# A change to a kernel

A Trainium2 kernel in Tile. Each change is traced through the code before it is run; then its result is given, and at the end why.

## The inputs

From the reference program:

~~~python
D_MODEL = 1024
BATCH = 1
SEQ = 1024
DEPTH = 1
CTX_LEN = 256
GRID_W = 64
HG_HEADS = 4
HG_DK = 128
HG_DV = 128
HG_WIDTH = HG_HEADS * HG_DK
HG_CHUNK = 64
RG_WIDTH = 512
RG_BLOCKS = 8
RG_BLOCK = RG_WIDTH // RG_BLOCKS
RG_CONV = 4
RG_C = 8.0
MIX_WIDTH = HG_WIDTH + RG_WIDTH
IN_COLS = 5 * HG_WIDTH + 2 * RG_WIDTH
D_FF = -(-8 * D_MODEL // (3 * 256)) * 256
N_MOD = 6
EPS = 1e-6
kernel_name = 'hybrid_hgrn2_rglru_prefix_dit_block'
_drawn_inputs = setup_inputs
def setup_inputs(seed: int = 0) -> dict:
    key = jax.random.key(seed)
    ks = jax.random.split(key, 24)
    def nrm(k, shape, scale):
        return scale * jax.random.normal(k, shape, jnp.float32)
    a0 = jax.random.uniform(ks[16], (DEPTH, 2, RG_WIDTH), jnp.float32, 0.9, 0.999)
    s = a0 ** (1.0 / RG_C)
    return {
        'x': nrm(ks[0], (BATCH, SEQ, D_MODEL), 1.0),
        'c': nrm(ks[1], (BATCH, D_MODEL), 1.0),
        'ctx': nrm(ks[2], (BATCH, CTX_LEN, D_MODEL), 1.0),
        'c_ctx': nrm(ks[3], (D_MODEL,), 1.0),
        'w_mod': nrm(ks[4], (DEPTH, D_MODEL, N_MOD * D_MODEL), 0.5 * D_MODEL ** -0.5),
        'b_mod': nrm(ks[5], (DEPTH, N_MOD * D_MODEL), 0.02),
        'norm_g': 1.0 + nrm(ks[6], (DEPTH, 4, D_MODEL), 0.02),
        'w_in': nrm(ks[7], (DEPTH, D_MODEL, IN_COLS), D_MODEL ** -0.5),
        'hg_lb_logits': nrm(ks[8], (DEPTH, 2, HG_WIDTH), 1.0),
        'hg_gnorm': 1.0 + nrm(ks[9], (DEPTH, HG_DV), 0.02),
        'rg_conv_w': nrm(ks[10], (DEPTH, RG_CONV, RG_WIDTH), RG_CONV ** -0.5),
        'rg_conv_b': nrm(ks[11], (DEPTH, RG_WIDTH), 0.02),
        'rg_w_a': nrm(ks[12], (DEPTH, 2, RG_BLOCKS, RG_BLOCK, RG_BLOCK), RG_BLOCK ** -0.5),
        'rg_b_a': nrm(ks[13], (DEPTH, 2, RG_WIDTH), 0.02),
        'rg_w_x': nrm(ks[14], (DEPTH, 2, RG_BLOCKS, RG_BLOCK, RG_BLOCK), RG_BLOCK ** -0.5),
        'rg_b_x': nrm(ks[15], (DEPTH, 2, RG_WIDTH), 0.02),
        'rg_lambda': jnp.log(s) - jnp.log1p(-s),
        'w_out': nrm(ks[17], (DEPTH, MIX_WIDTH, D_MODEL), MIX_WIDTH ** -0.5),
        'w_ffn_gate': nrm(ks[18], (DEPTH, D_MODEL, D_FF), D_MODEL ** -0.5),
        'w_ffn_up': nrm(ks[19], (DEPTH, D_MODEL, D_FF), D_MODEL ** -0.5),
        'w_ffn_down': nrm(ks[20], (DEPTH, D_FF, D_MODEL), D_FF ** -0.5),
    }
def setup_inputs(seed=0):
    import zlib
    import numpy as np
    out = dict(_drawn_inputs(seed))
    spreads = {}
    factors = {'ctx': 3.455,
     'norm_g': 4.122,
     'hg_gnorm': 76.477,
     'rg_b_a': 105.462,
     'rg_b_x': 92.507,
     'rg_conv_b': 8.404,
     'c_ctx': 3.589}
    for name, (base, spread) in spreads.items():
        noise = np.random.default_rng([zlib.crc32(name.encode()), seed]).standard_normal(out[name].shape)
        drawn = base * np.exp(spread * noise) if base else spread * noise
        out[name] = jnp.asarray(drawn.astype(out[name].dtype))
    for name, factor in factors.items():
        out[name] = (out[name] * factor).astype(out[name].dtype)
    return out
~~~

## The kernel

This version passes the check below.

~~~python
from contextlib import ExitStack
import numpy as np
import concourse.bass as bass
import concourse.tile as tile
from concourse import mybir
from concourse._compat import with_exitstack
F32 = mybir.dt.float32
F32R = mybir.dt.float32r
U8 = mybir.dt.uint8
AF = mybir.ActivationFunctionType
ALU = mybir.AluOpType
PSUM = bass.MemoryType.PSUM
DRAM = bass.MemoryType.DRAM
P = 128
D = 1024
KD = D // P
SEQ = 1024
CTX = 256
T = SEQ + CTX
HW_ = 512
NH = 4
FF = 2816
KF = FF // P
EPS = 1e-6
NR = 77
LEVELS = (1, 2, 4, 8, 16, 32)
def level_masks():
    s = np.arange(P)[:, None]
    t = np.arange(P)[None, :]
    out = [s == t]
    for m in LEVELS:
        out.append((s // (2 * m) == t // (2 * m)) & (s // m != t // m))
    return np.concatenate([x.astype(np.float32) for x in out], axis=1)
def view(base, off, dims):
    return bass.AP(base.tensor, base.offset + off, [base.ap[0], *dims])
@with_exitstack
def block_kernel(ctx: ExitStack, tc: tile.TileContext, x, c, cx, c_ctx, w_mod, b_mod, norm_g, w_in, lb_logits, gnorm,
                 conv_w, conv_b, w_a, b_a, w_x, b_x, lam, w_out, w_g, w_u, w_d, identity, masks, out):
    nc = tc.nc
    V, S, G, PE, SP = nc.vector, nc.scalar, nc.gpsimd, nc.tensor, nc.sync
    const = ctx.enter_context(tc.tile_pool(name="const", bufs=1))
    dram = ctx.enter_context(tc.tile_pool(name="dram", bufs=1, space=DRAM))
    psm = ctx.enter_context(tc.tile_pool(name="psm", bufs=4, space=PSUM))
    psx = ctx.enter_context(tc.tile_pool(name="psx", bufs=4, space=PSUM))
    sm = ctx.enter_context(tc.tile_pool(name="sm", bufs=4))
    def ps_mm():
        return psm.tile([P, 512], F32, tag="mm", name="mm")
    def ps_x():
        return psx.tile([P, 512], F32, tag="px", name="px")
    OMG = ((0, 4), (4, 7), (7, 8))
    om_d = [[dram.tile([e - a, P, 512], F32, name=f"om_d{a}{b}") for b in range(2)] for a, e in OMG]
    g_d = [[dram.tile([P, 512], F32, name=f"g_d{n}_{j}") for j in range(KF // 2)] for n in range(7)]
    mod_d = [dram.tile([1, D], F32, name=f"mod_d{j}") for j in range(4)]
    x1_d = [dram.tile([P, D], F32, name=f"x1_d{i}") for i in range(8)]
    ident = const.tile([P, P], F32, name="ident")
    SP.dma_start(ident, identity)
    setup = ExitStack()
    tmp0 = setup.enter_context(tc.tile_pool(name="tmp0", bufs=1, side="right"))
    rowc = tmp0.tile([16, P], F32, name="rowc")
    SP.dma_start(rowc[0:8], c)
    SP.dma_start(rowc[8:16], c_ctx)
    rows = tmp0.tile([NR, P], F32, name="rows")
    r0 = 0
    offs, small = {}, []
    for name, src, n in (("lb", lb_logits, 8), ("cw", conv_w, 16), ("cb", conv_b, 4), ("ba", b_a, 8), ("bx", b_x, 8), ("lam", lam, 8),
                         ("gn", gnorm, 1), ("bm", b_mod[0:16], 16), ("g0", norm_g[0:8], 8)):
        small.append((rows[r0:r0 + n], src))
        offs[name] = r0
        r0 += n
    mask = const.tile([P, 7, P], U8, name="mask")
    neg_half = const.tile([P, 8], F32, name="neg_half")
    V.memset(neg_half, -0.5)
    ones = const.tile([P, 1], F32, name="ones")
    V.memset(ones, 1.0)
    zeros = const.tile([P, 1], F32, name="zeros")
    V.memset(zeros, 0.0)
    pt = ps_x()
    PE.transpose(pt[:, :16], rowc, ident[:16, :16])
    cc = const.tile([P, 16], F32, name="cc")
    cs = const.tile([P, 16], F32, name="cs")
    V.tensor_copy(cc, pt[:, :16])
    S.activation(cs, pt[:, :16], AF.Sigmoid)
    c2 = const.tile([P, KD, 2], F32, name="c2")
    V.tensor_mul(c2, cs.rearrange("p (v k) -> p k v", v=2), cc.rearrange("p (v k) -> p k v", v=2))
    c4 = const.tile([P, KD, 4], F32R, name="c4")
    S.activation(c4[:, :, 0:2], c2, AF.Copy)
    V.tensor_sub(c4[:, :, 2:4], c2, c4[:, :, 0:2].bitcast(F32))
    cols = const.tile([P, NR], F32, name="cols")
    def col(name, j, n=1):
        return cols[:, offs[name] + j:offs[name] + j + n]
    def view1(ap, j):
        return ap[8 * j:8 * j + 8].rearrange("(o a) p -> o (a p)", o=1)
    def rstd_from(sumsq, n, width):
        ms = sm.tile([P, 4], F32, tag="ms", name="ms")
        V.tensor_scalar(ms[:, :width], sumsq, 1.0 / n, EPS, op0=ALU.mult, op1=ALU.add)
        rs = sm.tile([P, 4], F32, tag="rs", name="rs")
        G.tensor_tensor(rs[:, :width], ms[:, :width], neg_half[:, :width], op=ALU.pow)
        return rs
    def split(hi, lo, src):
        S.activation(hi, src, AF.Copy)
        V.tensor_sub(lo, src, hi.bitcast(F32))
    def mm3(ps, lh, ll, rh, rl, first, last):
        PE.matmul(ps, lh, rh, start=first, stop=False)
        PE.matmul(ps, lh, rl, start=False, stop=False)
        PE.matmul(ps, ll, rh, start=False, stop=last)
    def pool(name, side="left"):
        return tc.tile_pool(name=name, bufs=1, side=side, reuse_waits="tile")
    ph1 = ExitStack()
    hpool = ph1.enter_context(pool("hpool"))
    wpool = ph1.enter_context(pool("wpool"))
    BL = ((0, 512), (512, 512), (1024, 256))
    hh = [hpool.tile([P, KD, n], F32R, name=f"hh{b}") for b, (_, n) in enumerate(BL)]
    hl = [hpool.tile([P, KD, n], F32R, name=f"hl{b}") for b, (_, n) in enumerate(BL)]
    prepped = {}
    def prep_w(c0):
        raw = wpool.tile([P, KD, P], F32, tag="raw", name="raw", bufs=2)
        SP.dma_start(raw, w_in[:, c0:c0 + P].rearrange("(k p) f -> p k f", p=P))
        hi = wpool.tile([P, KD, P], F32R, tag="whi", name="whi", bufs=2)
        lo = wpool.tile([P, KD, P], F32R, tag="wlo", name="wlo", bufs=2)
        split(hi, lo, raw)
        prepped[c0] = hi, lo
    def inproj(c0, blocks, evac):
        if c0 not in prepped:
            prep_w(c0)
        hi, lo = prepped.pop(c0)
        for b in blocks:
            n = BL[b][1]
            ps = ps_mm()
            for k in range(KD):
                mm3(ps[:, :n], hi[:, k, :], lo[:, k, :], hh[b][:, k, :], hl[b][:, k, :], k == 0, k == KD - 1)
            evac(b, ps[:, :n])
    with pool("st") as st:
        xt = {}
        def load_x(b):
            for i in range(4 * b, 4 * b + (4 if b < 2 else 2)):
                xt[i] = st.tile([P, D], F32, tag="xt", name="xt", bufs=6)
                SP.dma_start(xt[i], x[i * P:(i + 1) * P, :] if i < 8 else cx[(i - 8) * P:(i - 7) * P, :])
        def norm_x(b):
            for i in range(4 * b, 4 * b + (4 if b < 2 else 2)):
                ss = sm.tile([P, 1], F32, tag="ss", name="ss")
                jk = st.tile([P, D], F32, tag="jk", name="jk")
                S.activation(jk, xt[i], AF.Square, accum_out=ss)
                rs = rstd_from(ss, D, 1)
                V.tensor_scalar_mul(xt[i], xt[i], rs[:, 0:1])
        def turn(b, k):
            pt = ps_x()
            n = BL[b][1]
            for i in range(n // P):
                PE.transpose(pt[:, i * P:(i + 1) * P], xt[4 * b + i][:, k * P:(k + 1) * P], ident)
            return pt[:, :n]
        pm = [ps_mm() for _ in range(4)]
        wms = []
        def load_wm(k):
            wms.append(st.tile([P, 2, D], F32, tag="wm", name="wm", bufs=3))
            for n in range(2):
                SP.dma_start(wms[k][:, n, :], w_mod[k * P:(k + 1) * P, n * D:(n + 1) * D])
        with tc.manual_schedule(engines={nc.sync.engine}):
            load_wm(0)
            load_wm(1)
            load_x(0)
            for k in range(2, KD):
                load_wm(k)
                for dst, src in small[2 * k - 4:2 * k - 2]:
                    SP.dma_start(dst, src)
            prep_w(0)
            load_x(1)
            prep_w(HW_)
            load_x(2)
            mk = st.tile([P, 7 * P], F32, name="mk")
            SP.dma_start(mk, masks)
        for k in range(KD):
            for n in range(4):
                wh = st.tile([P, 512], F32R, tag="wmh", name="wmh", bufs=3)
                wl = st.tile([P, 512], F32R, tag="wml", name="wml", bufs=3)
                split(wh, wl, wms[k][:, n // 2, n % 2 * 512:(n % 2 + 1) * 512])
                for i, w in enumerate((wh, wl)):
                    PE.matmul(pm[n][:4, :], c4[:, k, :], w, start=(k == 0 and i == 0), stop=(k == KD - 1 and i == 1))
        norm_x(0)
        xa = st.tile([P, KD, 512], F32, name="xa")
        for k in range(KD):
            S.activation(xa[:, k, :], turn(0, k), AF.Copy)
        pt = ps_x()
        PE.transpose(pt[:, :NR], rows, ident[:NR, :NR])
        V.tensor_copy(cols, pt[:, :NR])
        la = const.tile([P, 8], F32, name="la")
        lg = const.tile([P, 8], F32, name="lg")
        ls = const.tile([P, 8], F32, name="ls")
        ls2 = const.tile([P, 8], F32, name="ls2")
        lp = const.tile([P, 8], F32, name="lp")
        S.activation(la, col("lam", 0, 8), AF.Abs)
        S.activation(lg, la, AF.Sigmoid, scale=-1.0)
        V.tensor_scalar(ls, lg, -1.0, 2.0, op0=ALU.mult, op1=ALU.add)
        V.reciprocal(ls, ls)
        V.tensor_mul(ls, ls, lg)
        V.tensor_mul(ls2, ls, ls)
        V.tensor_scalar_mul(lp, ls2, 1.0 / 17.0)
        for n in (15, 13, 11, 9, 7, 5, 3):
            V.scalar_tensor_tensor(lp, lp, 1.0 / n, ls2, op0=ALU.add, op1=ALU.mult)
        V.scalar_tensor_tensor(lp, lp, 1.0, ls, op0=ALU.add, op1=ALU.mult)
        V.tensor_scalar_min(la, col("lam", 0, 8), 0.0)
        V.scalar_tensor_tensor(la, lp, -2.0, la, op0=ALU.mult, op1=ALU.add)
        loga = const.tile([P, 8], F32, name="loga")
        nloga = const.tile([P, 8], F32, name="nloga")
        V.tensor_scalar_mul(loga, la, 8.0)
        V.tensor_scalar_mul(nloga, la, -8.0)
        lbe = const.tile([P, 8], F32, name="lbe")
        lbr = const.tile([P, 8], F32, name="lbr")
        lb = const.tile([P, 8], F32, name="lb")
        omlb = const.tile([P, 8], F32, name="omlb")
        V.tensor_sub(lbe, col("lb", 0, 8), col("lb", 0, 8))
        S.activation(lbe, lbe, AF.Exp)
        V.reciprocal(lbr, lbe)
        V.tensor_mul(lbe, lbe, lbr)
        V.tensor_sub(lb, lbe, lbe)
        V.tensor_scalar(omlb, lb, -1.0, 1.0, op0=ALU.mult, op1=ALU.add)
        mrow = st.tile([4, 2 * D], F32, name="mrow")
        for n in range(4):
            if n % 2:
                V.tensor_copy(mrow[:, n * 512:(n + 1) * 512], pm[n][:4, :])
            else:
                S.activation(mrow[:, n * 512:(n + 1) * 512], pm[n][:4, :], AF.Copy)
        pt = ps_x()
        for j in range(16):
            PE.transpose(pt[:, 4 * j:4 * j + 4], mrow[:, j * P:(j + 1) * P], ident[0:4, 0:4])
        mcol = st.tile([P, 16, 2], F32, name="mcol")
        ptv = pt[:, 0:64].rearrange("p (j h v) -> p j h v", h=2, v=2)
        V.tensor_copy(mcol, ptv[:, :, 1, :])
        V.tensor_add(mcol, mcol, ptv[:, :, 0, :])
        V.tensor_add(mcol, mcol, col("bm", 0, 16).unsqueeze(2).to_broadcast([P, 16, 2]))
        V.scalar_tensor_tensor(mcol[:, 8:16, :], mcol[:, 8:16, :], 1.0, col("g0", 0, 8).unsqueeze(2).to_broadcast([P, 8, 2]),
                               op0=ALU.add, op1=ALU.mult)
        for b in range(3):
            n = BL[b][1]
            v = b // 2
            if b:
                norm_x(b)
            for k in range(KD):
                src = turn(b, k) if b else xa[:, k, :]
                hf = st.tile([P, 512], F32, tag="hf", name="hf", bufs=3)
                S.activation(hh[b][:, k, :], src, AF.Identity, bias=mcol[:, k, v:v + 1], scale=mcol[:, 8 + k, v:v + 1])
                V.tensor_scalar(hf[:, :n], src, mcol[:, 8 + k, v:v + 1], mcol[:, k, v:v + 1], op0=ALU.mult, op1=ALU.add)
                V.tensor_sub(hl[b][:, k, :], hf[:, :n], hh[b][:, k, :].bitcast(F32))
        V.tensor_copy(mask.rearrange("p a b -> p (a b)"), mk)
    setup.close()
    cur = [None]
    def slot(tag, shape, bufs):
        return cur[0].tile(shape, F32, tag=tag, name=tag, bufs=bufs)
    def mod_rows():
        for j in range(4):
            for n in range(2):
                acc = slot("acc", [P, 512], 1)
                c0 = (2 + j) * D + n * 512
                for k in range(KD):
                    rw = ogp.tile([P, 4, P], F32, tag="on", name="on", bufs=2).rearrange("p a b -> p (a b)")
                    SP.dma_start(rw, w_mod[k * P:(k + 1) * P, c0:c0 + 512])
                    if k == 0:
                        V.tensor_scalar_mul(acc, rw, c2[:, k, 0:1])
                    else:
                        V.scalar_tensor_tensor(acc, rw, c2[:, k, 0:1], acc, op0=ALU.mult, op1=ALU.add)
                    yield
                yield
                ps = ps_x()
                PE.matmul(ps[0:1, :], ones, acc, start=True, stop=True)
                br, gr = (slot("kt", [P, 4, P], 2).rearrange("p a b -> p (a b)") for _ in range(2))
                SP.dma_start(br[0:1, :], view1(b_mod, 2 + j)[:, n * 512:(n + 1) * 512])
                V.tensor_add(br[0:1, :], br[0:1, :], ps[0:1, :])
                if j != 1:
                    SP.dma_start(gr[0:1, :], view1(norm_g, {0: 1, 2: 2, 3: 3}[j])[:, n * 512:(n + 1) * 512])
                    V.scalar_tensor_tensor(br[0:1, :], br[0:1, :], 1.0 if j == 2 else 0.0, gr[0:1, :], op0=ALU.add, op1=ALU.mult)
                SP.dma_start(mod_d[j][:, n * 512:(n + 1) * 512], br[0:1, :])
    steps = mod_rows()
    def mod_steps(n):
        for _ in range(n):
            next(steps, None)
    def rg_gates():
        bd = slot("bd", [P, 4, 4, P], 1)
        G.memset(bd, 0.0)
        for d in range(2):
            for w, src in ((0, w_a), (1, w_x)):
                for e in range(2):
                    SP.dma_start(bd[e * 64:(e + 1) * 64, :, 2 * d + w, e * 64:(e + 1) * 64],
                                 src[d].rearrange("(t e) i j -> e i t j", e=2)[e])
        return bd
    def rg_unit(t, bd):
        ul = slot("ul", [P, 16, 67], 1)
        uc = slot("uc", [P, 259], 1)
        G.memset(ul[:, :, 0:2], 0.0)
        G.memset(ul[:, :, 66:67], 0.0)
        G.memset(uc[:, 0:2], 0.0)
        G.memset(uc[:, 258:259], 0.0)
        def ev_u(b, ps):
            if b < 2:
                S.activation(ul[:, 8 * b:8 * b + 8, 2:66], ps.rearrange("p (r w) -> p r w", w=64), AF.Copy)
            else:
                S.activation(uc[:, 2:258], ps, AF.Copy)
        inproj(5 * HW_ + t * P, (0, 1, 2), ev_u)
        run_later()
        v = slot("v", [P, T], 2)
        vl = v[:, 0:SEQ].rearrange("p (r w) -> p r w", w=64)
        V.tensor_scalar(vl, ul[:, :, 0:64], col("cw", t), col("cb", t), op0=ALU.mult, op1=ALU.add)
        V.tensor_scalar(v[:, SEQ:], uc[:, 0:CTX], col("cw", t), col("cb", t), op0=ALU.mult, op1=ALU.add)
        for j in range(1, 4):
            V.scalar_tensor_tensor(vl, ul[:, :, j:j + 64], col("cw", 4 * j + t), vl, op0=ALU.mult, op1=ALU.add)
            V.scalar_tensor_tensor(v[:, SEQ:], uc[:, j:j + CTX], col("cw", 4 * j + t), v[:, SEQ:], op0=ALU.mult, op1=ALU.add)
        gg = slot("gg", [P, SEQ], 2)
        def ev_g(b, ps):
            t2 = slot("t2", [P, 512], 2)
            S.activation(t2, ps, AF.Square, scale=0.044715 ** 0.5)
            V.scalar_tensor_tensor(t2, t2, 1.0, ps, op0=ALU.add, op1=ALU.mult)
            S.activation(t2, t2, AF.Sigmoid, scale=2.0 * (2.0 / np.pi) ** 0.5)
            V.tensor_mul(gg[:, b * 512:(b + 1) * 512], t2, ps)
        inproj(5 * HW_ + 512 + t * P, (0, 1), ev_g)
        rr, xx, tt = [], [], []
        for d in range(2):
            r = slot("r", [P, T], 2)
            ii = slot("ii", [P, T], 2)
            for o, n in BL:
                for w, dst, bn in ((0, r, "ba"), (1, ii, "bx")):
                    ps = ps_x()
                    PE.matmul(ps[:, :n], bd[:, t, 2 * d + w, :], v[:, o:o + n], start=True, stop=True)
                    S.activation(dst[:, o:o + n], ps[:, :n], AF.Sigmoid, bias=col(bn, 4 * d + t))
            th = slot("th", [P, T], 2)
            j = 4 * d + t
            S.activation(th, r, AF.Tanh, scale=nloga[:, j:j + 1])
            V.tensor_mul(ii, ii, v)
            rr.append(r)
            xx.append(ii)
            tt.append(th)
        for d in range(2):
            j = 4 * d + t
            S.activation(rr[d], rr[d], AF.Exp, scale=loga[:, j:j + 1])
            a2 = slot("a2", [P, T], 1)
            V.tensor_mul(a2, rr[d], rr[d])
            V.scalar_tensor_tensor(tt[d], a2, 1.0, tt[d], op0=ALU.add, op1=ALU.mult)
        hs = []
        for d in range(2):
            S.activation(tt[d], tt[d], AF.Sqrt)
            V.tensor_mul(xx[d], xx[d], tt[d])
            v2 = xx[d]
            def fl(a, o, n):
                return view(a, o + n - 1, [(-1, n)]) if d else a[:, o:o + n]
            V.tensor_tensor_scan(fl(v2, SEQ, CTX), fl(rr[d], SEQ, CTX), fl(v2, SEQ, CTX), initial=0.0, op0=ALU.mult, op1=ALU.add)
            last = v2[:, SEQ:SEQ + 1] if d else v2[:, T - 1:T]
            V.tensor_tensor_scan(fl(v2, 0, SEQ), fl(rr[d], 0, SEQ), fl(v2, 0, SEQ), initial=last, op0=ALU.mult, op1=ALU.add)
            hs.append(v2[:, 0:SEQ])
        V.tensor_add(hs[0], hs[0], hs[1])
        V.tensor_mul(gg, gg, hs[0])
        for b in range(2):
            SP.dma_start(om_d[0][b][t], gg[:, b * 512:(b + 1) * 512])
    def hg_unit(h):
        q = slot("q", [P, SEQ], 1)
        f = slot("f", [P, 2, T], 1)
        ww = [slot("ww", [P, 2, 512, 2], 2) for _ in range(2)]
        kc = slot("kc", [P, 2, CTX], 1)
        def ev_q(b, ps):
            s = slot("tmp", [P, 512], 2)
            S.activation(s, ps, AF.Sigmoid)
            V.tensor_mul(q[:, b * 512:(b + 1) * 512], s, ps)
        inproj(h * P, (0, 1), ev_q)
        run_later()
        for d in range(2):
            j = d * NH + h
            def ev_z(b, ps):
                o, n = BL[b]
                fv = f[:, d, o:o + n]
                kv = ww[b][:, 1, :, d] if b < 2 else kc[:, d, :]
                S.activation(fv, ps, AF.Sigmoid)
                S.activation(kv, ps, AF.Sigmoid, scale=-1.0)
                S.activation(fv, fv, AF.Identity, bias=lb[:, j:j + 1], scale=omlb[:, j:j + 1])
                S.activation(kv, kv, AF.Copy, scale=omlb[:, j:j + 1])
                mod_steps(3)
            inproj((1 + d) * HW_ + h * P, (0, 1, 2), ev_z)
        vt = slot("vt", [P, 10, P], 1)
        def ev_v(b, ps):
            n = BL[b][1]
            tmp = slot("tmp", [P, 512], 2)
            S.activation(tmp[:, :n], ps, AF.Copy)
            pv = ps_x()
            for i in range(n // P):
                PE.transpose(pv[:, i * P:(i + 1) * P], tmp[:, i * P:(i + 1) * P], ident)
            S.activation(vt[:, 4 * b:4 * b + n // P, :].rearrange("p a b -> p (a b)"), pv[:, :n], AF.Copy)
        inproj(3 * HW_ + h * P, (0, 1, 2), ev_v)
        s_t = [slot("st", [P, 8, P], 2) for _ in range(2)]
        for d in range(2):
            fc = f[:, d, SEQ:]
            pr = slot("pr", [P, CTX], 1)
            if d == 0:
                V.tensor_tensor_scan(view(pr, CTX - 1, [(-1, CTX)]), view(fc, CTX - 1, [(-1, CTX)]), zeros.to_broadcast([P, CTX]),
                                     initial=1.0, op0=ALU.mult, op1=ALU.add)
                V.tensor_mul(kc[:, 0, 0:CTX - 1], kc[:, 0, 0:CTX - 1], pr[:, 1:CTX])
            else:
                V.tensor_tensor_scan(pr, fc, zeros.to_broadcast([P, CTX]), initial=1.0, op0=ALU.mult, op1=ALU.add)
                V.tensor_mul(kc[:, 1, 1:CTX], kc[:, 1, 1:CTX], pr[:, 0:CTX - 1])
        pk = ps_x()
        for d in range(2):
            for i in range(2):
                PE.transpose(pk[:, (2 * d + i) * P:(2 * d + i + 1) * P], kc[:, d, i * P:(i + 1) * P], ident)
        kct = slot("kt", [P, 4, P], 2)
        S.activation(kct.rearrange("p a b -> p (a b)"), pk, AF.Copy)
        pu = ps_x()
        for d in range(2):
            for i in range(2):
                PE.matmul(pu[:, d * P:(d + 1) * P], kct[:, 2 * d + i, :], vt[:, 8 + i, :], start=(i == 0), stop=(i == 1))
        S.activation(s_t[0][:, 0, :], pu[:, 0:P], AF.Copy)
        S.activation(s_t[1][:, 7, :], pu[:, P:2 * P], AF.Copy)
        at = [slot("at", [P, 4, P], 2) for _ in range(2)]
        tot = [None, None]
        kss = [None, None]
        for b in range(2):
            w = ww[b]
            fv = f[:, :, b * 512:(b + 1) * 512]
            qv = q[:, b * 512:(b + 1) * 512]
            kss[b] = slot("kl", [P, 512], 3)
            V.tensor_add(kss[b], w[:, 1, :, 0], w[:, 1, :, 1])
            V.tensor_mul(w[:, 0, :, 1], qv, fv[:, 0, :])
            V.tensor_mul(w[:, 0, :, 0], qv, fv[:, 1, :])
            pl = ps_x()
            for i in range(4):
                PE.matmul(pl[:, i * P:(i + 1) * P], kss[b][:, i * P:(i + 1) * P], qv[:, i * P:(i + 1) * P], start=True, stop=True)
            V.copy_predicated(at[b], mask[:, 0:1, :].to_broadcast([P, 4, P]), pl.rearrange("p (c t) -> p c t", c=4))
            tot[b] = (fv, T, 512)
        for li, m in enumerate(LEVELS + (64,)):
            nb = 512 // (2 * m)
            for b in range(2):
                w = ww[b]
                kl = slot("kl", [P, 512], 3)
                S.activation(kl.rearrange("p (j h r) -> p j h r", h=2, r=m), view(w, 1024, [(4 * m, nb), (2 * m + 1, 2), (2, m)]), AF.Copy)
                pl = ps_x()
                for i in range(4):
                    PE.matmul(pl[:, i * P:(i + 1) * P], kl[:, i * P:(i + 1) * P],
                              view(w, i * 256, [(4 * m, 64 // m), (2 * m + 1, 2), (2, m)]), start=True, stop=True)
                plv = pl.rearrange("p (c t) -> p c t", c=4)
                if m < 64:
                    V.copy_predicated(at[b], mask[:, li + 1:li + 2, :].to_broadcast([P, 4, P]), plv)
                else:
                    S.activation(at[b][0:64, :, 64:128], plv[0:64, :, 64:128], AF.Copy)
                    S.activation(at[b][64:128, :, 0:64], plv[64:128, :, 0:64], AF.Copy)
                tv, ts, tn = tot[b]
                wp = view(w, 2 * m + 1, [(1024, 2), (4 * m, nb), (2, m)])
                wsv = view(w, 0, [(1024, 2), (4 * m, nb), (2, m)])
                V.tensor_mul(wp, wp, view(tv, 0, [(ts, 2), (2, nb), (0, m)]))
                V.tensor_mul(wsv, wsv, view(tv, ts + 1, [(-ts, 2), (2, nb), (0, m)]))
                nt = slot(f"tot{m}", [P, 2, nb], 2)
                V.tensor_mul(nt, view(tv, 0, [(ts, 2), (2, nb)]), view(tv, 1, [(ts, 2), (2, nb)]))
                tot[b] = (nt, nb, nb)
        pus = {}
        for b, d in ((0, 0), (1, 1), (1, 0), (0, 1)):
            pk = ps_x()
            for i in range(4):
                PE.transpose(pk[:, i * P:(i + 1) * P], view(ww[b], 1024 + i * 256 + d, [(2, P)]), ident)
            kt = slot("kt", [P, 4, P], 2)
            S.activation(kt.rearrange("p a b -> p (a b)"), pk, AF.Copy)
            pu = ps_x()
            cs_ = [4 * b + i for i in range(4)] if d == 0 else [4 * b + 3 - i for i in range(4)]
            cs_ = [cc for cc in cs_ if cc != (7 if d == 0 else 0)]
            for cc in cs_:
                i = cc % 4
                PE.matmul(pu[:, i * P:(i + 1) * P], kt[:, i, :], vt[:, cc, :], start=True, stop=True)
            for cc in cs_:
                i = cc % 4
                nx = cc + 1 if d == 0 else cc - 1
                V.scalar_tensor_tensor(s_t[d][:, nx, :], s_t[d][:, cc, :], tot[b][0][:, d, i:i + 1], pu[:, i * P:(i + 1) * P],
                                       op0=ALU.mult, op1=ALU.add)
        ons = []
        for b in range(2):
            po = ps_x()
            for i in range(4):
                cc = 4 * b + i
                o = po[:, i * P:(i + 1) * P]
                PE.matmul(o, at[b][:, i, :], vt[:, cc, :], start=True, stop=False)
                PE.matmul(o, view(ww[b], i * 256 + 1, [(2, P)]), s_t[0][:, cc, :], start=False, stop=False)
                PE.matmul(o, view(ww[b], i * 256, [(2, P)]), s_t[1][:, cc, :], start=False, stop=True)
            ss = sm.tile([P, 4], F32, tag="ss4", name="ss4")
            jk = slot("jk", [P, P], 1)
            for i in range(4):
                S.activation(jk, po[:, i * P:(i + 1) * P], AF.Square, accum_out=ss[:, i:i + 1])
            rs = rstd_from(ss, P, 4)
            on = ogp.tile([P, 4, P], F32, tag="on", name="on", bufs=2)
            V.tensor_mul(on, po.rearrange("p (c t) -> p c t", c=4), rs.unsqueeze(2).to_broadcast([P, 4, P]))
            ons.append(on)
        def turn_out():
            for b, on in enumerate(ons):
                pt = ps_x()
                for i in range(4):
                    PE.transpose(pt[:, i * P:(i + 1) * P], on[:, i, :], ident)
                S.activation(og[h][:, b * 512:(b + 1) * 512], pt, AF.Copy, scale=col("gn", 0))
        later.append(turn_out)
    later = []
    def run_later():
        while later:
            later.pop(0)()
    ogp = ph1.enter_context(pool("ogp"))
    og = [ogp.tile([P, SEQ], F32, name=f"og{h}") for h in range(NH)]
    with pool("hgp", "right") as cur[0]:
        for h in range(NH):
            hg_unit(h)
        for _ in steps:
            pass
    with pool("rgp", "right") as cur[0]:
        bd = rg_gates()
        for t in range(4):
            rg_unit(t, bd)
    ph2 = ExitStack()
    wop = ph2.enter_context(pool("wop", "right"))
    woh = [wop.tile([P, D], F32R, name=f"woh{k}") for k in range(KD)]
    wol = [wop.tile([P, D], F32R, name=f"wol{k}") for k in range(KD)]
    for h in range(NH):
        def ev_gt(b, ps):
            s = ogp.tile([P, 512], F32, tag="sg", name="sg", bufs=2)
            S.activation(s, ps, AF.Sigmoid)
            V.tensor_mul(s, s, ps)
            V.tensor_mul(s, s, og[h][:, b * 512:(b + 1) * 512])
            SP.dma_start(om_d[1][b][h] if h < 3 else om_d[2][b][0], s)
        inproj(4 * HW_ + h * P, (0, 1), ev_gt)
    for k in range(KD):
        r = (k + NH) % KD * P
        raw = wpool.tile([P, KD, P], F32, tag="raw", name="raw", bufs=2).rearrange("p a b -> p (a b)")
        SP.dma_start(raw, w_out[r:r + P, :])
        split(woh[k], wol[k], raw)
    ph1.close()
    ph3 = ExitStack()
    bp = ph3.enter_context(pool("bp"))
    whl = ph3.enter_context(pool("whl"))
    rawp = ph3.enter_context(pool("raw00"))
    bop = {n: [bp.tile([P, 4, 512], F32R, name=f"{n}{s}") for s in "hl"] for n in ("b11", "b21")}
    x1p = ph3.enter_context(pool("x1p"))
    fst = ExitStack()
    fpool = fst.enter_context(pool("fpool"))
    ff = [fpool.tile([P, KD, 512], F32, name=f"f{b}") for b in range(2)]
    def wsplit(src):
        hi = whl.tile([P, 4, P], F32R, tag="wh", name="wh", bufs=4)
        lo = whl.tile([P, 4, P], F32R, tag="wl", name="wl", bufs=4)
        split(hi, lo, src)
        return hi, lo
    raw_at = {(0, 0): rawp}
    def load_half(j, w, h):
        raw = raw_at[j % 2, h].tile([P, 4, 2 * P], F32, tag=f"r{w}", name=f"r{w}")
        SP.dma_start(raw, (w_g, w_u)[w][h * 512:(h + 1) * 512, 2 * j * P:(2 * j + 2) * P].rearrange("(k p) f -> p k f", p=P))
        return raw
    def load_ffn(j):
        raws.append(tuple(tuple(load_half(j, w, h) for h in range(2)) for w in range(2)))
    def prod(ps, lh, n):
        rh, rl = bop[n]
        for k in range(4):
            mm3(ps, lh[0][:, k, :], lh[1][:, k, :], rh[:, k, :], rl[:, k, :], k == 0, k == 3)
    def both(ops, bn, mk_ps):
        ps = [mk_ps(), mk_ps()]
        for i in range(2):
            prod(ps[i], wsplit(ops[i]), bn)
        return ps
    def put(n, src, k):
        split(bop[n][0][:, k, :], bop[n][1][:, k, :], src)
    op_st = ExitStack()
    op = op_st.enter_context(pool("op"))
    mg = op.tile([P, 3, D], F32, name="mg")
    for j in range(3):
        SP.dma_start(mg[:, j, :], mod_d[j].to_broadcast([P, D]))
    def om_load(i):
        omp = op if i % 2 else wop
        oml = omp.tile([P, KD, P], F32R, tag="oml", name="oml")
        omh = omp.tile([P, KD, P], F32R, tag="omh", name="omh")
        b, o = i // 4, (i % 4) * P
        for m, (a, e) in enumerate(OMG):
            raw = wop.tile([P, 4, P], F32, tag="omr", name="omr", bufs=2)
            SP.dma_start(raw[:, 0:e - a, :], om_d[m][b][:, :, o:o + P].rearrange("k p t -> p k t"))
            split(omh[:, a:e, :], oml[:, a:e, :], raw[:, 0:e - a, :])
        return omh, oml
    def out_mm(om):
        po = [ps_mm(), ps_mm()]
        for k in range(KD):
            for n in range(2):
                h = slice(n * 512, (n + 1) * 512)
                mm3(po[n], om[0][:, k, :], om[1][:, k, :], woh[k][:, h], wol[k][:, h], k == 0, k == KD - 1)
        return po
    def out_chain(i, po):
        xr = op.tile([P, D], F32, tag="xr", name="xr", bufs=2)
        SP.dma_start(xr, x[i * P:(i + 1) * P, :])
        ss = sm.tile([P, 2], F32, tag="ss2", name="ss2")
        x1 = x1p.tile([P, D], F32, tag="x1", name="x1", bufs=2)
        for n in range(2):
            S.activation(x1[:, n * 512:(n + 1) * 512], po[n], AF.Square, accum_out=ss[:, n:n + 1])
        s1 = sm.tile([P, 1], F32, tag="s1", name="s1")
        V.tensor_add(s1, ss[:, 0:1], ss[:, 1:2])
        rs = rstd_from(s1, D, 1)
        for n in range(2):
            V.scalar_tensor_tensor(x1[:, n * 512:(n + 1) * 512], po[n], rs[:, 0:1], mg[:, 0, n * 512:(n + 1) * 512],
                                   op0=ALU.mult, op1=ALU.mult)
        V.tensor_add(xr, x1, xr)
        SP.dma_start(x1_d[i], xr)
        sq = sm.tile([P, 1], F32, tag="s1", name="s1")
        S.activation(x1, xr, AF.Square, accum_out=sq)
        rs = rstd_from(sq, D, 1)
        V.scalar_tensor_tensor(x1, xr, rs[:, 0:1], mg[:, 2, :], op0=ALU.mult, op1=ALU.mult)
        V.tensor_add(x1, x1, mg[:, 1, :])
        return x1
    def out_turn(i, x1):
        b, o = i // 4, (i % 4) * P
        for g in range(2):
            pt = ps_x()
            for k in range(4):
                PE.transpose(pt[:, k * P:(k + 1) * P], x1[:, (4 * g + k) * P:(4 * g + k + 1) * P], ident)
            S.activation(ff[b][:, 4 * g:4 * g + 4, o:o + P], pt.rearrange("p (k t) -> p k t", k=4), AF.Copy)
    def right_sums(i):
        if i >= 4:
            t = slice((i - 4) * P, (i - 3) * P)
            b11, b21, b12, b22 = ff[0][:, 0:4, t], ff[0][:, 4:8, t], ff[1][:, 0:4, t], ff[1][:, 4:8, t]
            V.tensor_sub(b12, b22, b12)
            V.tensor_add(b11, b11, b12)
            V.tensor_sub(b21, b21, b11)
    raw0 = [load_half(0, w, 0) for w in range(2)]
    prev = None
    for i in range(8):
        po = out_mm(om_load(i))
        if prev is not None:
            out_turn(i - 1, prev)
            right_sums(i - 1)
        prev = out_chain(i, po)
        if i == 4:
            for k in range(KD):
                put("b11" if k < 4 else "b21", ff[0][:, k, :], k % 4)
    op_st.close()
    ph2.close()
    for at in ((0, 1), (1, 0), (1, 1)):
        raw_at[at] = ph3.enter_context(pool(f"raw{at[0]}{at[1]}", "right"))
    raws = []
    raw0 += [load_half(0, w, 1) for w in range(2)]
    raws.append(((raw0[0], raw0[2]), (raw0[1], raw0[3])))
    load_ffn(1)
    tp = ph3.enter_context(pool("tp", "right"))
    for n in ("t2", "t3", "t4", "t1", "b22"):
        bop[n] = [tp.tile([P, 4, 512], F32R, name=f"{n}{s}") for s in "hl"]
    def first(j):
        yield both([r[0][:, :, 0:P] for r in raws[j]], "b11", ps_mm)
        yield both([r[1][:, :, 0:P] for r in raws[j]], "b21", ps_x)
    begun = [list(first(0))]
    out_turn(7, prev)
    right_sums(7)
    def ev(tag, bufs):
        return evp.tile([P, 512], F32, tag=tag, name=tag, bufs=bufs)
    def pair(j):
        if j > 1:
            load_ffn(j)
            begun.append(list(first(j)))
        px, py = begun[j]
        g = {}
        def gated(n, up):
            S.activation(g[n], g[n], AF.Silu)
            V.tensor_mul(g[n], g[n], up)
        if j:
            u2 = [ev("u2", 4) for _ in range(2)]
            g["11"], cu = ev("g11", 2), ev("cu", 2)
        else:
            t, v = (x1p.tile([P, D], F32, tag="x1", name="x1", bufs=2) for _ in range(2))
            u2 = [t[:, 0:512], t[:, 512:1024]]
            g["11"], cu = v[:, 0:512], v[:, 512:1024]
        for i in range(2):
            S.activation(u2[i], px[i], AF.Copy)
        for i, t in enumerate((g["11"], cu)):
            V.tensor_add(t, u2[i], py[i])
        gated("11", cu)
        ops = {n: [] for n in ("s2", "s3", "a22", "s1", "s4")}
        for r in raws[j]:
            a11, a12, a21, a22 = r[0][:, :, 0:P], r[1][:, :, 0:P], r[0][:, :, P:], r[1][:, :, P:]
            V.tensor_add(a21, a21, a22)
            V.tensor_sub(a11, a21, a11)
            V.tensor_sub(a12, a12, a11)
            for n, t in (("s2", a11), ("s3", a11), ("a22", a22), ("s1", a21), ("s4", a12)):
                ops[n].append(t)
        px = both(ops["s2"], "t2", ps_mm)
        for i in range(2):
            V.tensor_sub(ops["s3"][i], ops["a22"][i], ops["s2"][i])
            V.tensor_add(u2[i], u2[i], px[i])
        yield
        py = both(ops["s3"], "t3", ps_x)
        yield
        px = both(ops["a22"], "t4", ps_mm) if j == 0 else None
        yield
        u3 = [ev("u3", 2) for _ in range(2)]
        for i in range(2):
            V.tensor_add(u3[i], u2[i], py[i])
        px = px or both(ops["a22"], "t4", ps_mm)
        g["21"], cu = ev("g21", 1), ev("cu", 2)
        for i, t in enumerate((g["21"], cu)):
            V.tensor_add(t, u3[i], px[i])
        gated("21", cu)
        py = both(ops["s1"], "t1", ps_x)
        g["22"] = ev("g22", 1)
        for i, t in enumerate((g["22"], u3[1])):
            V.tensor_add(t, u3[i], py[i])
            V.tensor_add(u2[i], u2[i], py[i])
        gated("22", u3[1])
        px = both(ops["s4"], "b22", ps_mm)
        g["12"] = ev("g12", 1)
        for i, t in enumerate((g["12"], u2[1])):
            V.tensor_add(t, u2[i], px[i])
        gated("12", u2[1])
        for n, t in ((0, g["11"]), (2, g["21"]), (4, g["22"])):
            SP.dma_start(g_d[n][j], t)
        q1, q2, q3, q4 = (ev("q", 4) for _ in range(4))
        V.tensor_add(q1, g["12"], g["22"])
        V.tensor_sub(q2, q1, g["11"])
        V.tensor_sub(q3, g["11"], g["12"])
        V.tensor_sub(q4, g["21"], q2)
        for n, t in ((1, q2), (3, q3), (5, q1), (6, q4)):
            SP.dma_start(g_d[n][j], t)
    it = pair(0)
    for n, b, k0 in (("t2", 0, 0), ("t3", 1, 0), ("t4", 0, 4)):
        for k in range(4):
            put(n, ff[b][:, k0 + k, :], k)
        if n == "t2":
            begun.append(list(first(1)))
        next(it)
    for k in range(4):
        V.tensor_sub(ff[1][:, k, :], ff[1][:, k + 4, :], ff[0][:, k, :])
        put("t1", ff[1][:, k, :], k)
    for k in range(4):
        put("b22", ff[1][:, k + 4, :], k)
    fst.close()
    evp = ph3.enter_context(pool("evp"))
    for _ in it:
        pass
    for j in range(1, KF // 2):
        for _ in pair(j):
            pass
    ph3.close()
    with pool("gsp", "right") as gsp, pool("wdp") as wdp:
        NJ = KF // 2
        wd = []
        late = {j: gsp.tile([P, D], F32, name=f"wd{j}") for j in (20, 21)}
        for j in range(KF):
            wd.append(late[j] if j in late else (gsp if j in (0, 2, 4) else wdp).tile([P, D], F32, name=f"wd{j}"))
        lo_, hi_ = slice(0, 512), slice(512, 1024)
        def ahead(n, j, dst, src):
            with tc.high_priority() if n == 0 and j < 3 else ExitStack():
                SP.dma_start(dst, src)
        def left(n, j):
            raw = gsp.tile([P, 512], F32, tag="gr", name="gr", bufs=3)
            ahead(n, j, raw, g_d[n][j])
            h = gsp.tile([P, 512], F32R, tag="gh", name="gh", bufs=6)
            lo = gsp.tile([P, 512], F32R, tag="gl", name="gl", bufs=6)
            split(h, lo, raw)
            return h, lo
        def right(n, j):
            a, b = wd[2 * j], wd[2 * j + 1]
            if n == 0:
                ahead(n, j, a[:, lo_], w_d[2 * j * P:(2 * j + 1) * P, lo_])
                src = a[:, lo_]
            elif n == 1:
                SP.dma_start(a[:, hi_], w_d[2 * j * P:(2 * j + 1) * P, hi_])
                SP.dma_start(b, w_d[(2 * j + 1) * P:(2 * j + 2) * P, :])
                V.tensor_sub(a[:, hi_], b[:, hi_], a[:, hi_])
                V.tensor_add(a[:, lo_], a[:, lo_], a[:, hi_])
                src = a[:, lo_]
            elif n == 3:
                src = a[:, hi_]
            elif n == 4:
                V.tensor_sub(a[:, hi_], b[:, lo_], a[:, lo_])
                src = a[:, hi_]
            elif n == 5:
                V.tensor_sub(a[:, lo_], b[:, hi_], a[:, lo_])
                src = a[:, lo_]
            else:
                src = b[:, hi_ if n == 6 else lo_]
            h = gsp.tile([P, 512], F32R, tag="wh", name="wh", bufs=6)
            lo = gsp.tile([P, 512], F32R, tag="wl", name="wl", bufs=6)
            split(h, lo, src)
            return h, lo
        def down(n, acc, hold=0):
            held = []
            for j in range(NJ):
                l, r = left(n, j), right(n, j)
                if j >= NJ - hold:
                    held.append((l, r))
                    continue
                for i in range(4):
                    mm3(acc[i], l[0][:, i * P:(i + 1) * P], l[1][:, i * P:(i + 1) * P], r[0], r[1], j == 0, j == NJ - 1)
            for i in range(4 if hold else 0):
                for m, (l, r) in enumerate(held):
                    mm3(acc[i], l[0][:, i * P:(i + 1) * P], l[1][:, i * P:(i + 1) * P], r[0], r[1], False, m == hold - 1)
                yield i
        def run(n, mk_ps):
            acc = [mk_ps() for _ in range(4)]
            for _ in down(n, acc):
                pass
            return acc
        ya, yb = [], []
        px = run(0, ps_x)
        p1 = [wdp.tile([P, 512], F32, name=f"p1{i}") for i in range(4)]
        for i in range(4):
            S.activation(p1[i], px[i], AF.Copy)
        ya = [wdp.tile([P, D], F32, name=f"ya{i}") for i in range(4)]
        yb = [wdp.tile([P, D], F32, name=f"yb{i}") for i in range(4)]
        m5 = wdp.tile([P, D], F32, name="m5")
        SP.dma_start(m5, mod_d[3].to_broadcast([P, D]))
        ssa = sm.tile([P, 4], F32, name="ssa")
        ssb = sm.tile([P, 4], F32, name="ssb")
        jk = wdp.tile([P, 512], F32, name="jk")
        def done_half(y, i, ss, h):
            S.activation(jk, y[i][:, h], AF.Square, accum_out=ss[:, i:i + 1])
            V.tensor_mul(y[i][:, h], y[i][:, h], m5[:, h])
        py = run(1, ps_mm)
        for i in range(4):
            V.tensor_add(ya[i][:, hi_], p1[i], py[i])
        px = run(3, ps_x)
        for i in range(4):
            V.tensor_add(yb[i][:, hi_], ya[i][:, hi_], px[i])
        py = run(4, ps_mm)
        for i in range(4):
            V.tensor_add(yb[i][:, lo_], yb[i][:, hi_], py[i])
            done_half(yb, i, ssb, lo_)
        px = run(5, ps_x)
        def finish(y, i, r, ss, h):
            xr = wdp.tile([P, D], F32, tag="xr", name="xr", bufs=3)
            SP.dma_start(xr, x1_d[r // P])
            s2 = sm.tile([P, 1], F32, tag="s2", name="s2")
            S.activation(jk, y[:, h], AF.Square, accum_out=s2)
            V.tensor_add(s2, s2, ss[:, i:i + 1])
            rs = rstd_from(s2, D, 1)
            V.tensor_mul(y[:, h], y[:, h], m5[:, h])
            for n in (lo_, hi_):
                V.scalar_tensor_tensor(y[:, n], y[:, n], rs[:, 0:1], xr[:, n], op0=ALU.mult, op1=ALU.add)
                SP.dma_start(out[r:r + P, n], y[:, n])
        for i in range(4):
            V.tensor_add(yb[i][:, hi_], yb[i][:, hi_], px[i])
            V.tensor_add(ya[i][:, hi_], ya[i][:, hi_], px[i])
        py = run(6, ps_mm)
        for i in range(4):
            finish(yb[i], i, 512 + i * P, ssb, hi_)
        for i in range(4):
            V.tensor_add(ya[i][:, hi_], ya[i][:, hi_], py[i])
            done_half(ya, i, ssa, hi_)
        px = [ps_x() for _ in range(4)]
        for i in down(2, px, 5):
            V.tensor_add(ya[i][:, lo_], p1[i], px[i])
            finish(ya[i], i, i * P, ssa, lo_)
_SHAPES = {
    'x': (SEQ, D), 'c': (8, P), 'ctx': (CTX, D), 'c_ctx': (8, P), 'w_mod': (D, 6 * D), 'b_mod': (48, P), 'norm_g': (32, P),
    'w_in': (D, 7 * HW_), 'hg_lb_logits': (8, P), 'hg_gnorm': (1, P), 'rg_conv_w': (16, P), 'rg_conv_b': (4, P),
    'rg_w_a': (2, 8, 64, 64), 'rg_b_a': (8, P), 'rg_w_x': (2, 8, 64, 64), 'rg_b_x': (8, P), 'rg_lambda': (8, P),
    'w_out': (D, D), 'w_ffn_gate': (D, FF), 'w_ffn_up': (D, FF), 'w_ffn_down': (FF, D),
}
def kernel(**inputs):
    import concourse.bacc as _bacc
    from concourse.bass_utils import run_bass_kernel_spmd as _run
    nc = _bacc.Bacc("TRN2", target_bir_lowering=False, num_devices=1)
    arrays, args = {}, []
    for name, shape in _SHAPES.items():
        arrays[f"in_{name}"] = np.ascontiguousarray(inputs[name]).reshape(shape)
    arrays["in_identity"] = np.eye(P, dtype=np.float32)
    arrays["in_masks"] = level_masks()
    for name, a in arrays.items():
        args.append(nc.dram_tensor(name, a.shape, mybir.dt.from_np(a.dtype), kind="ExternalInput").ap())
    args.append(nc.dram_tensor("out_0", (SEQ, D), F32, kind="ExternalOutput").ap())
    with tile.TileContext(nc) as tc:
        block_kernel(tc, *args)
    r = _run(nc, [arrays], core_ids=[0])
    return r.results[0]["out_0"].reshape(1, SEQ, D)
~~~

## The check

Each version is built for the chip and then run in the instruction-level simulator with its race detector on. The run must end, and the outputs must be finite and agree with the reference within bounds. A version can fail by a data race, a semaphore race, a deadlock, NaN or inf, wrong values, a read of memory that it has not written, or a refusal by the build. The simulator fills memory that was never written with NaN and refuses most reads of bytes that still belong to an earlier tile. Tile gives a tile its slot at its first write; tiles of one tag take their slots in the order in which the code first writes them, while other ready work may be reordered; a deadlock over slots is found when the kernel is built.

## Change 1, to the kernel above

~~~diff
--- before.py
+++ after.py
@@ -670,6 +670,8 @@
         for i in range(2):
             V.tensor_sub(ops["s3"][i], ops["a22"][i], ops["s2"][i])
             V.tensor_add(u2[i], u2[i], px[i])
+        if finish_pair:
+            finish_pair.pop()()
         yield
         py = both(ops["s3"], "t3", ps_x)
         yield
@@ -684,6 +686,7 @@
             V.tensor_add(t, u3[i], px[i])
         gated("21", cu)
         py = both(ops["s1"], "t1", ps_x)
+        yield
         g["22"] = ev("g22", 1)
         for i, t in enumerate((g["22"], u3[1])):
             V.tensor_add(t, u3[i], py[i])
@@ -694,6 +697,8 @@
         for i, t in enumerate((g["12"], u2[1])):
             V.tensor_add(t, u2[i], px[i])
         gated("12", u2[1])
+        finish_pair.append(lambda: left_sums(j, g))
+    def left_sums(j, g):
         for n, t in ((0, g["11"]), (2, g["21"]), (4, g["22"])):
             SP.dma_start(g_d[n][j], t)
         q1, q2, q3, q4 = (ev("q", 4) for _ in range(4))
@@ -703,6 +708,7 @@
         V.tensor_sub(q4, g["21"], q2)
         for n, t in ((1, q2), (3, q3), (5, q1), (6, q4)):
             SP.dma_start(g_d[n][j], t)
+    finish_pair = []
     it = pair(0)
     for n, b, k0 in (("t2", 0, 0), ("t3", 1, 0), ("t4", 0, 4)):
         for k in range(4):
@@ -717,11 +723,17 @@
         put("b22", ff[1][:, k + 4, :], k)
     fst.close()
     evp = ph3.enter_context(pool("evp"))
+    next(it)
+    for j in range(1, KF // 2):
+        nxt = pair(j)
+        if j == 1:
+            next(nxt)
+        for _ in it:
+            pass
+        it = nxt
     for _ in it:
         pass
-    for j in range(1, KF // 2):
-        for _ in pair(j):
-            pass
+    finish_pair.pop()()
     ph3.close()
     with pool("gsp", "right") as gsp, pool("wdp") as wdp:
         NJ = KF // 2
@@ -738,7 +750,8 @@
             ahead(n, j, raw, g_d[n][j])
             h = gsp.tile([P, 512], F32R, tag="gh", name="gh", bufs=6)
             lo = gsp.tile([P, 512], F32R, tag="gl", name="gl", bufs=6)
-            split(h, lo, raw)
+            with tc.high_priority() if n == 0 and j < 3 else ExitStack():
+                split(h, lo, raw)
             return h, lo
         def right(n, j):
             a, b = wd[2 * j], wd[2 * j + 1]
@@ -763,7 +776,8 @@
                 src = b[:, hi_ if n == 6 else lo_]
             h = gsp.tile([P, 512], F32R, tag="wh", name="wh", bufs=6)
             lo = gsp.tile([P, 512], F32R, tag="wl", name="wl", bufs=6)
-            split(h, lo, src)
+            with tc.high_priority() if n == 0 and j < 3 else ExitStack():
+                split(h, lo, src)
             return h, lo
         def down(n, acc, hold=0):
             held = []
~~~

### Trace

1. Hunks in diff order.
   - H1: in `pair`, before the first `yield`, `if finish_pair: finish_pair.pop()()`. It runs one deferred closure.
   - H2: a new `yield` after `py = both(ops["s1"], "t1", ps_x)`. It holds two px banks and `u2`, `u3`, `g`.
   - H3: the end of `pair` becomes `finish_pair.append(lambda: left_sums(j, g))`. The seven writes to `g_d[n][j]` and the four `q` tiles move into `left_sums`.
   - H4: `finish_pair = []` before `it = pair(0)`.
   - H5: a new driver. It has `next(it)`, a loop over j = 1..10 that starts pair(1) early, a drain of the last generator, and one `finish_pair.pop()()`.
   - H6, H7: `split` in `left` and `right` under `tc.high_priority()` for n == 0, j < 3 (tags gh, gl, wh, wl, 6 slots each).

2. Yields in the new `pair`: Y1 after the t2 products, Y2 after t3, Y3 after the j == 0 t4 products, Y4 after the t1 products. The setup loop over ("t2","t3","t4") calls `next(it)` three times, so pair(0) stands at Y3. At Y1 of pair(0) the list exists, because `finish_pair = []` comes before `it = pair(0)`, and it is empty, so nothing is popped. The names resolve.

3. Does pair(0) touch `evp` before it exists? For j = 0, `u2`, `g["11"]` and the first `cu` come from `x1p`. The first `ev(...)` is `u3`, after Y3, and `evp = ph3.enter_context(pool("evp"))` precedes the new `next(it)`. That `next` takes pair(0) to Y4. The operands t1 and b22 were put before `fst.close()`. This closes.

4. Driver, trip j = 1: `nxt = pair(1)` and `next(nxt)`. pair(1) skips `load_ffn`, since `if j > 1` is false, and uses `begun[1]`, made in the t2 trip. It emits t2 products and reaches `if finish_pair`. pair(0) is still at Y4 and its `append` lies after Y4, so the list is `[]` and nothing is popped. pair(1) stops at Y1. Then `for _ in it` finishes pair(0), giving the list [L0]. `it` is pair(1).

5. Banks in that overlap. Tag px has 4 slots: `begun[1]`'s two and pair(0)'s t1 two. pair(1) reads `begun[1]`'s in `V.tensor_add(t, u2[i], py[i])`, and pair(0) reads its own next. No more ps_x is taken until pair(1) resumes for t3, when `begun[1]`'s are already released. Tag mm: pair(0)'s t4 banks were consumed before Y4; pair(1) holds its t2 pair and reads it before Y1. Then b22 takes two. No wait circle.

6. SBUF slots in the overlap. `cu` has 2 slots: pair(0)'s second `cu` is one, pair(1)'s first is the other; pair(0)'s is last read in `gated("21", cu)`, written earlier. `g11` has 2 slots and only pair(1) takes one. `u2` has 4 slots and pair(1) takes two. `u3` has 2, both pair(0)'s, released in pair(0)'s remainder before pair(1) asks for its own. `wh`/`wl` in `whl` are each read by matmuls issued straight after their split. This closes.

7. Trip j = 2: `nxt = pair(2)` is created but not started, since `if j == 1` is false. `for _ in it` resumes pair(1) after Y1. The popping line is before Y1, so pair(1) passes it no more. pair(1) ends with `append`, and the list is [L0, L1]. Suspicion: does anything ever take L0?

8. Trip j = 3: pair(2) runs from its start. At its popping line the list is [L0, L1]. `pop()` without an index takes the last item, L1, and executes left_sums(1). It later appends L2, giving [L0, L2]. Middle trip j = 6: pair(5) pops L4, appends L5, giving [L0, L5]. Last trip j = 10: pair(9) pops L8, appends L9, giving [L0, L9]. After the loop `for _ in it` runs pair(10): it pops L9 and appends L10, giving [L0, L10]. The single `finish_pair.pop()()` runs L10. L0 remains.

9. Count check: appends are made by pairs 0..10, which is 11. Pops happen in pairs 2..10, which is 9, plus 1 at the end, which is 10. One closure is lost, and last-in-first-out order makes it L0. The closure variables `j` and `g` belong to each generator's own frame, so L1 to L10 write their own indices; none writes index 0.

10. Who else writes `g_d[n][0]`? The only writes are `SP.dma_start(g_d[n][j], t)` in the two loops of `left_sums`. So all seven DRAM tiles `g_d0_0` to `g_d6_0` have no writer. The reader is `ahead(n, j, raw, g_d[n][j])` in `left`; `down(0, acc)` begins with j = 0, so the first read for the down products is of `g_d[0][0]`, a tile never written. It feeds `split(h, lo, raw)` and `mm3(acc[i], ...)`, and every output row would inherit it.

11. Steady-state slots for the remaining pairs: `g21`, `g22`, `g12` have one slot each. In pair(j), left_sums(j-1) runs before Y1, ahead of the first write of the next `g21`, so its reads of the previous tiles come first. `g11` of j and of j-1 live together in 2 slots. `q` has 4 slots per call: each is read by its DMA, `q1` and `q2` also by the VectorE chain, and the next call reuses them later. For pair(0) the skipped closure means its `g` tiles in `evp` simply have fewer readers, so they are released sooner. No deadlock.

12. Raw halves: `load_ffn(2)` runs in pair(2) after pair(0) and pair(1) have ended, and refills parity 0, whose last reader was pair(0)'s s4 split. Closes.

13. H6 and H7: the splits for n = 0, j = 0..2 take the first three of six slots in each tag, still in code order. ScalarE and VectorE operands are unchanged. Raising their priority cannot remove their dependency on `raw`, `a[:, lo_]` or the DMAs. No new operand form or space appears.

14. Weighing: the change is meant as a software pipeline and its slot and bank use holds. The certain fault, on every schedule, is that left_sums(0) is never traced, so seven DRAM tiles are read with no write. A tile takes its place at its first write (in SBUF and PSUM), and no instruction writes this one, so this read has nothing valid behind it. Whether it is reported as an unwritten read or later as NaN depends on the reporting point; the read comes first. The forecast is a read of never-written memory, with NaN as the alternative.

Verdict before the run: it reads memory that it has not written, or goes out of bounds (chance of passing: 2 in 100).

### Result

The version produced NaN or inf.

~~~text
NonfiniteError: g_d0_0_75 has 65536 nan elements, 100%
~~~

## Trying a fix

Steps 7 to 10 found it: the closure for pair 0 is never popped. `g_d0_0_75` begins with the name of `g_d[0][0]`, and 65536 is its 128 × 512 elements, all unwritten. It must run before pair(1) resumes, because `g21`, `g22` and `g12` have one slot each.

~~~diff
--- before.py
+++ after.py
@@ -732,4 +732,6 @@
             pass
         it = nxt
+        if j == 1:
+            finish_pair.pop()()
     for _ in it:
         pass
~~~

In trip 1 the list holds only pair 0's closure, which now writes all seven tiles of index 0. Pairs 2 to 10 then pop one each and the last call takes index 10: 11 appends, 11 pops. Its four `q` tiles fit, and its reads precede pair(1)'s `g21`, `g22` and `g12`. No pool grows. What remains is a race or slot circle, in the overlap or the raised splits, that the NaN hid; that seems unlikely. Chance of passing: 90 in 100.

The patched version passed the check.

The run confirms that writing pair 0's closure after pair(0) ends removes the NaN and that 11 appends meet 11 pops; the patched version was not run on a chip. The patch cures the fault, giving up only deferral of that closure into a later pair. "It must run before pair(1) resumes" is too strong: pair(1)'s first write of `g21` waits for every reader of pair 0's tile, also one that the code names later, and such a reader is ready work that may go first. The raised splits were not tested alone. The NaN could not have hidden a slot circle in them or in the overlap, because the build finds such a circle and the failed version had been built.

## Why change 1 failed

The deciding rule, that every deferred store has to be emitted, comes from the code; the NaN fill comes from the check's description. Before the change, each pair issued its own stores at its end, so no closure could be left behind. A chip would be harmed too (not run): the down products would use whatever those DRAM bytes held.

The trace in hindsight. The cause was reached. Steps 7 to 10 decided it, and recounted, these hold. Step 14, and the verdict with it, is false in the kind of report that it forecasts: no unwritten-read refusal was raised, and the check reported a `NonfiniteError`. The rule that it cites, "A tile takes its place at its first write", does not settle which report comes; the message shows the unwritten DRAM tile full of NaN. Its named alternative, NaN, is what came. The result agrees that the build found no slot deadlock (steps 5, 6, 11), and the patched version passed with the overlap of pair(0) and pair(1) in place.

To carry over. When stores are moved into closures that a software pipeline pops later, list appends and pops trip by trip through the prologue and the drain, and check which entry each pop takes and that every closure runs before its data is read.
